# A change to a kernel

A Trainium2 kernel in Tile. Each change is traced through the code before it is run; then its result is given, and at the end why.

## The inputs

From the reference program:

~~~python
D_MODEL = 1024
BATCH = 1
SEQ = 512
DEPTH = 2
D_MIX = D_MODEL
ATTN_WIDTH = D_MIX // 2
ATTN_HEAD_DIM = 64
ATTN_HEADS = ATTN_WIDTH // ATTN_HEAD_DIM
DILATED_PATTERNS = ((128, 1), (512, 4), (2048, 16))
ROPE_THETA = 10000.0
MLSTM_WIDTH = D_MIX - ATTN_WIDTH
MLSTM_HEADS = 4
MLSTM_HEAD_DIM = MLSTM_WIDTH // MLSTM_HEADS
MLSTM_CHUNK = 128
MLSTM_CONV = 5
PROJ_COLS = 3 * ATTN_WIDTH + 4 * MLSTM_WIDTH + 4 * MLSTM_HEADS
D_FF = ((8 * D_MODEL // 3 + 255) // 256) * 256
FFN_CONV = 3
NORM_EPS = 1e-6
NEG_INF = -1e30
kernel_name = 'hybrid_dilated_attn_mlstm_convffn'
_drawn_inputs = setup_inputs
def setup_inputs(seed: int = 0) -> dict:
    key = jax.random.key(seed)
    ks = jax.random.split(key, 16)
    def nrm(k, shape, scale):
        return jax.random.normal(k, shape, jnp.float32) * scale
    base = jnp.stack([jnp.zeros((MLSTM_HEADS,), jnp.float32),
                      jnp.linspace(3.0, 6.0, MLSTM_HEADS, dtype=jnp.float32)], axis=0)
    gate_b = (nrm(ks[5], (DEPTH, 2, 2, MLSTM_HEADS), 0.1) + base[None, None]).reshape(DEPTH, 4 * MLSTM_HEADS)
    return {
        'x': nrm(ks[0], (BATCH, SEQ, D_MODEL), 1.0),
        'mix_pre_g': 1.0 + nrm(ks[1], (DEPTH, D_MODEL), 0.02),
        'w_in': nrm(ks[2], (DEPTH, D_MODEL, PROJ_COLS), D_MODEL ** -0.5),
        'mlstm_conv_w': nrm(ks[3], (DEPTH, MLSTM_CONV, 2 * MLSTM_WIDTH), MLSTM_CONV ** -0.5),
        'mlstm_conv_b': nrm(ks[4], (DEPTH, 2 * MLSTM_WIDTH), 0.02),
        'mlstm_gate_b': gate_b,
        'mlstm_head_g': 1.0 + nrm(ks[6], (DEPTH, MLSTM_WIDTH), 0.02),
        'w_out': nrm(ks[7], (DEPTH, D_MIX, D_MODEL), D_MIX ** -0.5),
        'mix_post_g': 1.0 + nrm(ks[8], (DEPTH, D_MODEL), 0.02),
        'ffn_pre_g': 1.0 + nrm(ks[9], (DEPTH, D_MODEL), 0.02),
        'w_up': nrm(ks[10], (DEPTH, D_MODEL, 2 * D_FF), D_MODEL ** -0.5),
        'ffn_conv_w': nrm(ks[11], (DEPTH, FFN_CONV, 2 * D_FF), FFN_CONV ** -0.5),
        'ffn_conv_b': nrm(ks[12], (DEPTH, 2 * D_FF), 0.02),
        'w_down': nrm(ks[13], (DEPTH, D_FF, D_MODEL), D_FF ** -0.5),
        'ffn_post_g': 1.0 + nrm(ks[14], (DEPTH, D_MODEL), 0.02),
    }
def setup_inputs(seed=0):
    import zlib
    import numpy as np
    out = dict(_drawn_inputs(seed))
    spreads = {}
    factors = {'mlstm_conv_b': 3.234, 'ffn_post_g': 3.52}
    for name, (base, spread) in spreads.items():
        noise = np.random.default_rng([zlib.crc32(name.encode()), seed]).standard_normal(out[name].shape)
        drawn = base * np.exp(spread * noise) if base else spread * noise
        out[name] = __import__('jax').numpy.asarray(drawn.astype(out[name].dtype))
    for name, factor in factors.items():
        out[name] = (out[name] * factor).astype(out[name].dtype)
    return out
~~~

## The kernel

This version passes the check below. Parts that the changes do not touch are left out, as marked.

~~~python
from collections import deque
from contextlib import ExitStack
import concourse.bass as bass
import concourse.tile as tile
from concourse import mybir
from concourse._compat import with_exitstack
F32 = mybir.dt.float32
F32R = mybir.dt.float32r
I32 = mybir.dt.int32
AF = mybir.ActivationFunctionType
ALU = mybir.AluOpType
AX = mybir.AxisListType
PSUM = bass.MemoryType.PSUM
P = 128
T = 512
D = 1024
KT = D // P
DEPTH = 2
NT = T // P
# ... lines 20 to 25 stand in the diff
_o = 0
for _n, _w in (("mix_pre", 8), ("mix_post", 8), ("ffn_pre", 8), ("ffn_post", 8), ("mcw", 40), ("mcb", 8),
               ("hg", 4), ("fcw", 132), ("fcb", 44), ("gb", 16)):
    PC[_n] = _o
    _o += _w
NPC = _o
CC = {}
_o = 0
for _n, _w in (("ident", 128), ("tri_f", 128), ("tri_b", 128), ("mask_f", 128), ("mask_b", 128),
               ("rowmask", 8), ("ind", 4), ("cos", 512), ("sin", 512), ("bias", 896)):
# ... lines 36 to 55 stand in the diff
        return pp.tile([P, T], F32, tag="t", bufs=2, name="t")
    def o_ps():
        return pp.tile([P, T], F32, tag="o", bufs=1, name="o")
# ... lines 59 to 92 stand in the diff
        nc.vector.tensor_scalar(t, prm[l][:, PC["hg"]:PC["hg"] + 4], 0.5, None, op0=ALU.mult)
# ... lines 94 to 100 stand in the diff
            plan.append(w_out[l, m])
        for m in range(44):
            plan.append(w_up[l, m])
        for m in range(8):
            plan += [w_down[l, m, :, 0:8, :], w_down[l, m, :, 8:16, :], w_down[l, m, :, 16:22, :]]
    raw_q = deque()
    ready = deque()
    nxt = [0, 0]
    def load_raw():
        i = nxt[0]
# ... lines 111 to 149 stand in the diff
        for _ in range(n if n is not None else 1 << 30):
            if next(gen, "end") == "end":
                return
    def rsqrt(ms, n):
        y = sm.tile([P, n], F32, tag=f"rs_y{n}", name="rs_y")
        a = sm.tile([P, n], F32, tag=f"rs_a{n}", name="rs_a")
        yi = y[:, :].bitcast(I32)
        nc.vector.tensor_scalar(yi, ms.bitcast(I32), 1, None, op0=ALU.logical_shift_right)
        nc.vector.tensor_scalar(yi, yi, -1.0, float(0x5F3759DF), op0=ALU.mult, op1=ALU.add)
        for _ in range(3):
            nc.vector.tensor_tensor(out=a, in0=y, in1=y, op=ALU.mult)
# ... lines 161 to 222 stand in the diff
            rt, row = pre_scale(sp)
# ... lines 224 to 230 stand in the diff
            for c in range(4):
                nc.tensor.transpose(gp[:, c * 32:(c + 1) * 32], gs[:, c * P:(c + 1) * P], ident[0:32, 0:32])
            gpv = gp[:, 0:P].rearrange("p (c g) -> p c g", c=4)
            G = mp.tile([P, 4, 16], F32, name="G")
            nc.scalar.copy(out=G, in_=gpv[:, :, 16:32])
            V = nc.vector
            V.tensor_tensor(out=G, in0=gpv[:, :, 0:16], in1=G, op=ALU.add)
            V.tensor_tensor(out=G, in0=G, in1=st["rt"][:, :].unsqueeze(2).broadcast_to([P, 4, 16]), op=ALU.mult)
# ... lines 239 to 241 left out
            fg, li = n32("fg"), n32("li")
            for d in range(2):
# ... lines 244 to 249 stand in the diff
            V.tensor_scalar(z, e, 2.0, None, op0=ALU.add)
            V.reciprocal(out=z, in_=z)
            V.tensor_tensor(out=z, in0=z, in1=e, op=ALU.mult)
            V.tensor_tensor(out=z2, in0=z, in1=z, op=ALU.mult)
            V.tensor_scalar(p_, z2, 1.0 / 17, None, op0=ALU.mult)
            for n in (15, 13, 11, 9, 7, 5, 3):
                V.scalar_tensor_tensor(out=p_, in0=p_, scalar=1.0 / n, in1=z2, op0=ALU.add, op1=ALU.mult)
            V.scalar_tensor_tensor(out=p_, in0=p_, scalar=1.0, in1=z, op0=ALU.add, op1=ALU.mult)
# ... lines 258 to 263 stand in the diff
            nc.tensor.matmul(out=bp[:, 16:32], lhsT=cc("tri_b"), rhs=fl[:, 16:32], start=True, stop=True)
            nc.tensor.matmul(out=bp[:, 32:64], lhsT=ones, rhs=fl, start=True, stop=True)
            bb = mp.tile([P, 64], F32, name="bb")
# ... lines 267 to 272 stand in the diff
            up = t_ps()
            nc.tensor.transpose(up[0:64, 0:P], U.rearrange("p d n -> p (d n)"), ident)
# ... lines 275 to 279 left out
            V.tensor_tensor_scan(out=cm[32:64, ::-1], data0=ut[32:64, ::-1], data1=ut[32:64, ::-1], initial=-3e38,
                                 op0=ALU.max, op1=ALU.max)
# ... lines 282 to 287 stand in the diff
            cml = cp[:, 0:64].rearrange("p (d n) -> p d n", d=2)
            cmt = cp[:, 64:128].rearrange("p (d n) -> p d n", d=2)
# ... lines 290 to 301 left out
            V.scalar_tensor_tensor(out=em, in0=em, scalar=-1.0, in1=bcum, op0=ALU.mult, op1=ALU.subtract)
            V.tensor_tensor(out=we, in0=U[:, :, 0:16], in1=ml, op=ALU.subtract)
            V.tensor_tensor(out=de, in0=mp16, in1=ml, op=ALU.subtract)
# ... lines 305 to 310 stand in the diff
            V.tensor_reduce(out=mpr, in_=dj, axis=AX.X, op=ALU.add)
            nm = mp.tile([64, P], F32, name="nm")
            V.tensor_scalar(nm, cm, mpr, -1.0, op0=ALU.max, op1=ALU.mult)
            gm = mp.tile([64, P], F32, name="gm")
            V.tensor_scalar(gm, nm, mpr, None, op0=ALU.add)
            bds = []
            for nme, src in (("bdm", nm), ("bdg", gm)):
# ... lines 318 to 335 stand in the diff
            w = lambda j: pr[:, PC["mcw"] + j * 8 + i:PC["mcw"] + j * 8 + i + 1]
            a = mp.tile([P, T], F32, tag="ca", name="ca")
            nc.scalar.activation(out=a, in_=u, func=AF.Identity, scale=w(2), bias=pr[:, PC["mcb"] + i:PC["mcb"] + i + 1])
            for j in (0, 1, 3, 4):
                s = j - 2
                o_, i_ = (slice(-s, T), slice(0, T + s)) if s < 0 else (slice(0, T - s), slice(s, T))
                nc.vector.scalar_tensor_tensor(out=a[:, o_], in0=u[:, i_], scalar=w(j), in1=a[:, o_],
                                               op0=ALU.mult, op1=ALU.add)
            nc.scalar.activation(out=u, in_=a, func=AF.Tanh, scale=0.5)
            r = mp.tile([P, T], F32, tag=name, name=name)
            nc.vector.scalar_tensor_tensor(out=r, in0=u, scalar=1.0, in1=a, op0=ALU.add, op1=ALU.mult)
            st[name] = r
        def tok_major(ps):
            vt = mp.tile([P, T], F32, tag="vt", name="vt")
            nc.scalar.copy(out=vt, in_=ps)
            tp = t_ps()
# ... lines 352 to 356 left out
        def mv_out(ps):
            v1 = mp.tile([P, 4, P + 1], F32, tag="v1", name="v1")
            nc.vector.tensor_tensor(out=v1[:, :, 0:P], in0=tok_major(ps), in1=rt_b(), op=ALU.mult)
# ... lines 360 to 379 stand in the diff
            for q in range(4):
                o_ = 32 * (q ^ 1)
                nc.scalar.copy(out=b[32 * q:32 * q + 32, :], in_=ps[o_:o_ + 32, :])
# ... lines 383 to 406 stand in the diff
                nc.vector.tensor_tensor_reduce(out=p_, in0=s, in1=biasT[:, o_:o_ + T], scale=-0.125, scalar=3e38,
                                               op0=ALU.add, op1=ALU.min, accum_out=mx)
# ... lines 409 to 413 left out
            def turn(p_, pt, qi):
                tp = t_ps()
# ... lines 416 to 418 left out
                hi = pt[0][:, :, qi * P:(qi + 1) * P]
# ... lines 420 to 424 left out
            for n, (a, qt) in enumerate(units):
# ... lines 426 to 429 left out
                if qt % 2 == 0:
                    pt = (mp.tile([P, 4, 2 * P], F32R, tag="pth", bufs=2, name="pth"),
                          mp.tile([P, 4, 2 * P], F32R, tag="ptl", bufs=2, name="ptl"))
# ... lines 433 to 445 stand in the diff
            em = st["em"].rearrange("p d n -> p (d n)")
            we, de = st["we"], st["de"]
            tp = t_ps()
# ... lines 449 to 452 left out
            for d in range(2):
                t = mp.tile([P, 3, P], F32, tag=f"kw{d}", name=f"kw{d}")
                wcol = we[:, d, h:h + 9:4]
                src = tv[:, 0:3, :] if d == 0 else tv[:, 3:0:-1, :]
# ... lines 457 to 477 left out
            sc = mp.tile([P, T], F32, tag="sc", name="sc")
            nc.scalar.activation(out=sc, in_=sp_, func=AF.Copy, scale=0.25 * KSC)
# ... lines 480 to 489 stand in the diff
                nc.vector.tensor_tensor(out=t, in0=t, in1=sc, op=ALU.mult)
# ... lines 491 to 497 stand in the diff
                Q.append(t)
                yield
            hs = mp.tile([P, 4, P], F32, tag="sc", name="hs")
            ssq = sm.tile([P, 4], F32, tag="ssq", name="ssq")
            for c in range(4):
# ... lines 503 to 514 left out
                nc.vector.scalar_tensor_tensor(out=r2, in0=dn, scalar=-1.0, in1=r2, op0=ALU.mult, op1=ALU.max)
                nc.vector.reciprocal(out=r2, in_=r2)
# ... lines 517 to 523 stand in the diff
            r = rsqrt(ssq[:, :], 4)
            nc.vector.tensor_tensor(out=hs, in0=hs, in1=r[:, :].unsqueeze(2).broadcast_to([P, 4, P]), op=ALU.mult)
# ... lines 526 to 612 stand in the diff
        def conv_out(ps, m, tag):
# ... lines 614 to 620 stand in the diff
            nc.vector.scalar_tensor_tensor(out=a[:, 0:T - 1], in0=u[:, 1:T], scalar=w(2), in1=a[:, 0:T - 1],
                                           op0=ALU.mult, op1=ALU.add)
            return a
        def unit(i, pg, pv):
# ... lines 625 to 628 left out
            hi = fp.tile([P, T], F32R, name=f"hh{i}")
            lo = fp.tile([P, T], F32R, name=f"hl{i}")
            nc.scalar.copy(out=hi, in_=v)
            lo_part(lo, v, hi)
# ... lines 633 to 680 stand in the diff
    c = np.zeros((P, NCC), f)
    def put(name, a):
# ... lines 683 to 689 left out
    rm = np.zeros((P, 8), f)
# ... lines 691 to 703 left out
    cos, sin = np.cos(ang).astype(f).T, np.sin(ang).astype(f).T
# ... lines 705 to 711 left out
def kernel(**inputs):
# ... lines 713 to 718 left out
    def tiles(w, cols):
        k, n = w.shape
        return w.reshape(k // P, P, n // cols, cols).transpose(2, 1, 0, 3)
    x = a["x"][0]
    xt = np.ascontiguousarray(x.T.reshape(KT, P, T).transpose(1, 0, 2))
    order = []
    for r in range(4):
        order += [12 + r, 16 + r, 20 + r, 24 + r, 8 + r, r, 4 + r]
    up_order = [m for i in range(FT) for m in (i, FT + i)]
    w_in = np.stack([tiles(a["w_in"][l][:, :3584], P)[order] for l in range(DEPTH)])
    w_g = np.stack([tiles(a["w_in"][l][:, 3584:], 16)[0] for l in range(DEPTH)])
    w_out = np.stack([tiles(a["w_out"][l], P) for l in range(DEPTH)])
    w_up = np.stack([tiles(a["w_up"][l], P)[up_order] for l in range(DEPTH)])
    w_down = np.stack([tiles(a["w_down"][l], P) for l in range(DEPTH)])
    par = []
    for l in range(DEPTH):
        cols = [feat(a[n][l]) for n in ("mix_pre_g", "mix_post_g", "ffn_pre_g", "ffn_post_g")]
# ... lines 736 to 738 left out
        par.append(np.concatenate(cols, axis=1))
    par = np.stack(par)
    nc = bacc.Bacc("TRN2", target_bir_lowering=False, num_devices=1)
    arrays, args = {}, []
    for name, v in (("xt", xt), ("w_in", w_in), ("w_g", w_g), ("w_out", w_out), ("w_up", w_up), ("w_down", w_down),
# ... lines 744 to 746 left out
        args.append(nc.dram_tensor(f"in_{name}", v.shape, mybir.dt.from_np(v.dtype), kind="ExternalInput").ap())
    args.append(nc.dram_tensor("out_0_dram", (P, KT, T), F32, kind="ExternalOutput").ap())
# ... lines 749 to 753 left out
~~~

## The check

Each version is built for the chip and then run in the instruction-level simulator with its race detector on. The run must end, and the outputs must be finite and agree with the reference within bounds. A version can fail by a data race, a semaphore race, a deadlock, NaN or inf, wrong values, a read of memory that it has not written, or a refusal by the build. The simulator fills memory that was never written with NaN and refuses most reads of bytes that still belong to an earlier tile. Tile gives a tile its slot at its first write; tiles of one tag take their slots in the order in which the code first writes them, while other ready work may be reordered; a deadlock over slots is found when the kernel is built.

## Change 1, to the kernel above

~~~diff
--- before.py
+++ after.py
@@ -20,6 +20,8 @@
 FF = 2816
 FT = FF // P
 EPS = 1e-6
+RAW = 3
+RING = 3
 HD = 128
 KSC = HD ** -0.5
 PC = {}
@@ -36,20 +38,24 @@
     CC[_n] = _o
     _o += _w
 NCC = _o
-NC0 = CC["cos"]
+NC0 = CC["tri_f"]
 @with_exitstack
 def tile_hybrid_block(ctx: ExitStack, tc: tile.TileContext, xt, w_in, w_g, w_out, w_up, w_down, par, cst, out):
     nc = tc.nc
     pool = lambda name, bufs=1, **kw: ctx.enter_context(tc.tile_pool(name=name, bufs=bufs, **kw))
     const = pool("const")
     base = pool("base")
-    wraw_p = pool("wraw", 3)
-    whi_p = pool("whi", 3)
-    wlo_p = pool("wlo", 3)
+    wraw_p = pool("wraw", RAW)
+    whi_p = pool("whi", RING)
+    wlo_p = pool("wlo", RING)
     sm = pool("sm", 2)
     pp = pool("pp", space=PSUM)
     def mm_ps():
         return pp.tile([P, T], F32, tag="mm", bufs=3, name="mm")
+    turn_ps = [0]
+    def mm4_ps():
+        turn_ps[0] += 1
+        return o_ps() if turn_ps[0] % 4 == 0 else mm_ps()
     def s_ps():
         return pp.tile([P, T], F32, tag="s", bufs=2, name="s")
     def t_ps():
@@ -59,34 +65,19 @@
     f32v = lambda ap: ap.bitcast(F32)
     def lo_part(dst, src, hi):
         nc.vector.tensor_tensor(out=dst, in0=src, in1=f32v(hi), op=ALU.subtract)
-    c0 = const.tile([P, NC0], F32, name="c0")
-    nc.sync.dma_start(out=c0, in_=cst[:, 0:NC0])
+    prm = [const.tile([P, NPC], F32, name=f"par{l}") for l in range(DEPTH)]
+    nc.scalar.dma_start(out=prm[0], in_=par[0])
     x = []
     for k in range(KT):
         xk = base.tile([P, T], F32, name=f"x{k}")
-        nc.sync.dma_start(out=xk, in_=xt[:, k, :])
+        nc.scalar.dma_start(out=xk, in_=xt[:, k, :])
         x.append(xk)
-    prm = []
-    for l in range(DEPTH):
-        t = const.tile([P, NPC], F32, name=f"par{l}")
-        nc.sync.dma_start(out=t, in_=par[l])
-        prm.append(t)
-    cc = lambda n, w=128: c0[:, CC[n]:CC[n] + w]
-    ident = cc("ident")
+    c0 = const.tile([P, NC0], F32, name="c0")
+    nc.scalar.dma_start(out=c0, in_=cst[:, 0:NC0])
+    nc.scalar.dma_start(out=prm[1], in_=par[1])
+    ident = c0
     ones = const.tile([P, P], F32, name="ones")
     nc.gpsimd.memset(ones, 1.0)
-    identr = const.tile([P, P], F32R, name="identr")
-    nc.vector.tensor_copy(out=identr, in_=ident)
-    maskr = []
-    for d in "fb":
-        t = const.tile([P, P], F32R, name=f"maskr_{d}")
-        nc.vector.tensor_copy(out=t, in_=cc(f"mask_{d}"))
-        maskr.append(t)
-    rowmask = cc("rowmask", 8)
-    sel = const.tile([P, 8, P], F32R, name="sel")
-    nc.vector.tensor_copy(out=sel, in_=rowmask.unsqueeze(2).broadcast_to([P, 8, P]))
-    ind = const.tile([P, 4, P], F32R, name="ind")
-    nc.vector.tensor_copy(out=ind, in_=cc("ind", 4).unsqueeze(2).broadcast_to([P, 4, P]))
     g05 = []
     for l in range(DEPTH):
         t = const.tile([P, 4], F32, name=f"g05_{l}")
@@ -94,7 +85,6 @@
         g05.append(t)
     plan = []
     for l in range(DEPTH):
-        plan.append(w_g[l])
         for m in range(28):
             plan.append(w_in[l, m])
         for m in range(8):
@@ -111,39 +101,55 @@
         if i >= len(plan):
             return
         nxt[0] += 1
-        _, nk, m = plan[i].shape
+        nk = plan[i].shape[1]
         raw = wraw_p.tile([P, 8, P], F32, tag="wraw", name="wraw")
-        nc.sync.dma_start(out=raw[:, 0:nk, 0:m], in_=plan[i])
-        raw_q.append((raw, nk, m))
-    def split_w():
+        nc.sync.dma_start(out=raw[:, 0:nk, :], in_=plan[i])
+        raw_q.append((raw, nk))
+    def split_w(alloc=None):
         if not raw_q:
-            return
-        raw, nk, m = raw_q.popleft()
-        hi = whi_p.tile([P, 8, P], F32R, tag="whi", name="whi")
-        lo = wlo_p.tile([P, 8, P], F32R, tag="wlo", name="wlo")
-        if m == 16:
-            nc.scalar.copy(out=hi[:, :, 0:16], in_=raw[:, :, 0:16])
-            lo_part(hi[:, :, 16:32], raw[:, :, 0:16], hi[:, :, 0:16])
-        else:
-            nc.scalar.copy(out=hi[:, 0:nk, :], in_=raw[:, 0:nk, :])
-            lo_part(lo[:, 0:nk, :], raw[:, 0:nk, :], hi[:, 0:nk, :])
-        ready.append((hi, lo))
+            return None
+        raw, nk = raw_q.popleft()
+        parts = {}
+        n = 8
+        k = 0
+        while k < nk:
+            if alloc is None:
+                hi = whi_p.tile([P, 8, P], F32R, tag="whi", name="whi")
+                lo = wlo_p.tile([P, 8, P], F32R, tag="wlo", name="wlo")
+            else:
+                hi, lo, n = alloc()
+            m = min(n, nk - k)
+            nc.scalar.copy(out=hi[:, 0:m, :], in_=raw[:, k:k + m, :])
+            lo_part(lo[:, 0:m, :], raw[:, k:k + m, :], hi[:, 0:m, :])
+            for j in range(m):
+                parts[k + j] = (hi[:, j, :], lo[:, j, :])
+            k += m
         load_raw()
+        return parts
+    wgs = {}
+    def load_gates(l):
+        graw = const.tile([P, KT, 16], F32, tag="graw", name="graw")
+        nc.sync.dma_start(out=graw, in_=w_g[l])
+        g = const.tile([P, KT, 32], F32R, tag="wg", name="wg")
+        nc.scalar.copy(out=g[:, :, 0:16], in_=graw)
+        lo_part(g[:, :, 16:32], graw, g[:, :, 0:16])
+        wgs[l] = g
+    load_gates(0)
     def take():
-        if not ready:
-            split_w()
-        return ready.popleft()
+        return ready.popleft() if ready else split_w()
     def prefetch(n):
         while len(ready) < n and raw_q:
-            split_w()
-    for _ in range(3):
+            ready.append(split_w())
+    for _ in range(RAW):
         load_raw()
-    def mac(ps, w, kk, rhs, first, last):
-        hi, lo = w
+    def mac(ps, w, kk, rhs, first, last, cols=None):
+        hi, lo = w[kk]
         rh, rl = rhs
-        nc.tensor.matmul(out=ps, lhsT=hi[:, kk, :], rhs=rh, start=first, stop=False)
-        nc.tensor.matmul(out=ps, lhsT=lo[:, kk, :], rhs=rh, start=False, stop=False)
-        nc.tensor.matmul(out=ps, lhsT=hi[:, kk, :], rhs=rl, start=False, stop=last)
+        if cols is not None:
+            rh, rl = rh[:, cols], rl[:, cols]
+        nc.tensor.matmul(out=ps, lhsT=hi, rhs=rh, start=first, stop=False)
+        nc.tensor.matmul(out=ps, lhsT=lo, rhs=rh, start=False, stop=False)
+        nc.tensor.matmul(out=ps, lhsT=hi, rhs=rl, start=False, stop=last)
     def run(gen, n=None):
         if gen is None:
             return
@@ -161,62 +167,137 @@
             nc.vector.scalar_tensor_tensor(out=a, in0=a, scalar=-0.5, in1=ms, op0=ALU.mult, op1=ALU.mult)
             nc.vector.scalar_tensor_tensor(out=y, in0=a, scalar=1.5, in1=y, op0=ALU.add, op1=ALU.mult)
         return y
-    def stat_add(sp, k, sq):
-        for t in range(NT):
-            nc.tensor.matmul(out=sp[:, k * NT + t:k * NT + t + 1], lhsT=sq[:, t * P:(t + 1) * P],
-                             rhs=ones[:, 0:1], start=True, stop=True)
-    def stat_rstd(sp):
-        ss = sm.tile([P, NT], F32, tag="ss", name="ss")
-        nc.vector.tensor_reduce(out=ss, in_=sp[:, 0:KT * NT].rearrange("p (k t) -> p t k", t=NT), axis=AX.X, op=ALU.add)
-        nc.vector.tensor_scalar(ss, ss, 1.0 / D, EPS, op0=ALU.mult, op1=ALU.add)
-        return rsqrt(ss[:, :], NT)
+    HW_ = T // 2
+    halves = [slice(0, HW_), slice(HW_, T)]
+    class Stats:
+        def __init__(self, own, tag):
+            self.own, self.tag = own, tag
+            self.acc = sm.tile([P, T], F32, tag="acc", name="acc")
+            self.sp = [None, None]
+            self.late = []
+        def add(self, src, n, hf):
+            cols = slice(0, T) if hf is None else halves[hf]
+            if n == 0:
+                nc.scalar.activation(out=self.acc[:, cols], in_=src, func=AF.Square)
+                return
+            if hf is None:
+                sq = sm.tile([P, T], F32, tag="sq", bufs=1, name="sq")
+            else:
+                tag = self.tag + ("l" if self.tag == "sqq" and n >= KT - self.own else "")
+                sq = sm.tile([P, HW_], F32, tag=tag, bufs=2, name=tag)
+            nc.scalar.activation(out=sq, in_=src, func=AF.Square)
+            if n < KT - self.own:
+                nc.gpsimd.tensor_tensor(out=self.acc[:, cols], in0=self.acc[:, cols], in1=sq, op=ALU.add)
+            else:
+                for h in ((0, 1) if hf is None else (hf,)):
+                    self.late.append((h, n, sq if hf is not None else sq[:, halves[h]]))
+        def flush(self):
+            for h, n, sq in self.late:
+                if n == KT - self.own:
+                    self.sp[h] = t_ps()
+                if n == KT - 1:
+                    self.sums(h, 0, self.acc[:, halves[h]])
+                self.sums(h, n - KT + self.own + 1, sq)
+            self.late = []
+        def sums(self, h, i, a):
+            for t in range(2):
+                nc.tensor.matmul(out=self.sp[h][:, i * 2 + t:i * 2 + t + 1], lhsT=a[:, t * P:(t + 1) * P],
+                                 rhs=ones[:, 0:1], start=True, stop=True)
+        def rstd(self, hf):
+            ss = sm.tile([P, 2], F32, tag="ss", bufs=4, name="ss")
+            nc.vector.tensor_reduce(out=ss, in_=self.sp[hf][:, 0:2 * (self.own + 1)].rearrange("p (i t) -> p t i", t=2),
+                                    axis=AX.X, op=ALU.add)
+            nc.vector.tensor_scalar(ss, ss, 1.0 / D, EPS, op0=ALU.mult, op1=ALU.add)
+            return rsqrt(ss[:, :], 2)
     def row_of(r):
-        dg = sm.tile([P, NT, P], F32, tag="dg", bufs=1, name="dg")
-        for t in range(NT):
+        dg = sm.tile([P, 2, P], F32, tag="dg", bufs=1, name="dg")
+        for t in range(2):
             nc.vector.tensor_scalar(dg[:, t, :], ident, r[:, t:t + 1], None, op0=ALU.mult)
         ps = s_ps()
-        nc.tensor.matmul(out=ps, lhsT=ones, rhs=dg.rearrange("p t n -> p (t n)"), start=True, stop=True)
-        return ps
-    def square(src):
-        sq = sm.tile([P, T], F32, tag="sq", name="sq")
-        nc.scalar.activation(out=sq, in_=src, func=AF.Square)
-        return sq
-    def act_parts(k, tags=("xh", "xl")):
-        hi = base.tile([P, T], F32R, tag=f"{tags[0]}{k}", name="ah")
-        lo = base.tile([P, T], F32R, tag=f"{tags[1]}{k}", name="al")
+        nc.tensor.matmul(out=ps[:, 0:HW_], lhsT=ones, rhs=dg.rearrange("p t n -> p (t n)"), start=True, stop=True)
+        return ps[:, 0:HW_]
+    def act_parts(k):
+        hi = base.tile([P, T], F32R, tag=f"xh{k}", name="ah")
+        lo = base.tile([P, T], F32R, tag=f"xl{k}", name="al")
         return hi, lo
-    def pre_operand(l, k, gname, sp):
-        g = prm[l][:, PC[gname] + k:PC[gname] + k + 1]
-        hi, lo = act_parts(k)
-        nc.scalar.activation(out=hi, in_=x[k], func=AF.Copy, scale=g)
-        nc.vector.scalar_tensor_tensor(out=lo, in0=x[k], scalar=g, in1=f32v(hi), op0=ALU.mult, op1=ALU.subtract)
-        stat_add(sp, k, square(x[k]))
-        return hi, lo
-    def pre_scale(sp):
-        r = stat_rstd(sp)
-        ps = row_of(r)
+    def pre_operand(g, k, ops, st, hf):
+        cols = slice(0, T) if hf is None else halves[hf]
+        hi, lo = ops[k][0][:, cols], ops[k][1][:, cols]
+        xk = x[k][:, cols]
+        nc.scalar.activation(out=hi, in_=xk, func=AF.Copy, scale=g)
+        nc.vector.scalar_tensor_tensor(out=lo, in0=xk, scalar=g, in1=f32v(hi), op0=ALU.mult, op1=ALU.subtract)
+        st.add(xk, k, hf)
+    def pre_scale(st):
+        rt = sm.tile([P, NT], F32, tag="rt", name="rt")
         row = base.tile([P, T], F32, tag="prow", name="prow")
-        nc.scalar.copy(out=row, in_=ps)
-        return r, row
-    def post_and_pre(l, mg, sp, gname, nl, ngname, final=False):
-        r = stat_rstd(sp)
-        row = row_of(r)
-        sp2 = t_ps()
-        ops = []
-        for k in range(KT):
-            g = prm[l][:, PC[gname] + k:PC[gname] + k + 1]
-            nc.vector.scalar_tensor_tensor(out=mg[k], in0=mg[k], scalar=g, in1=row, op0=ALU.mult, op1=ALU.mult)
-            nc.vector.tensor_tensor(out=x[k], in0=x[k], in1=mg[k], op=ALU.add)
-            if final:
-                nc.sync.dma_start(out=out[:, k, :], in_=x[k])
-            else:
-                ops.append(pre_operand(nl, k, ngname, sp2))
-        return ops, sp2
-    def mixer(l, xp, sp, mp):
+        st.flush()
+        for hf in range(2):
+            r = st.rstd(hf)
+            nc.vector.tensor_copy(out=rt[:, 2 * hf:2 * hf + 2], in_=r)
+            nc.scalar.copy(out=row[:, halves[hf]], in_=row_of(r))
+        return rt, row
+    class Post:
+        def __init__(self, l, gname, nl, ngname, own):
+            self.l, self.gname, self.nl, self.ngname = l, gname, nl, ngname
+            self.final = nl >= DEPTH
+            self.mg = [None] * KT
+            self.st = Stats(own, "sqp")
+            self.ops = {}
+            self.st2 = None
+        def finish(self, hf):
+            cols = halves[hf]
+            with tc.high_priority():
+                row = row_of(self.st.rstd(hf))
+            if not self.final and hf == 0:
+                self.st2 = Stats(1, "sqq")
+            for k in range(KT):
+                c = PC[self.gname] + k
+                m = self.mg[k][:, cols]
+                nc.vector.scalar_tensor_tensor(out=m, in0=m, scalar=prm[self.l][:, c:c + 1], in1=row, op0=ALU.mult, op1=ALU.mult)
+                e = nc.gpsimd if k % 2 else nc.vector
+                e.tensor_tensor(out=x[k][:, cols], in0=x[k][:, cols], in1=m, op=ALU.add)
+                if self.final:
+                    nc.sync.dma_start(out=out[:, k, cols], in_=x[k][:, cols])
+                else:
+                    if hf == 0:
+                        self.ops[k] = act_parts(k)
+                    c = PC[self.ngname] + k
+                    pre_operand(prm[self.nl][:, c:c + 1], k, self.ops, self.st2, hf)
+    def first_group(ws, pss, xp, extra=None):
+        for hf in range(2):
+            cols = halves[hf]
+            for k in range(KT):
+                if extra is not None:
+                    extra(k, cols)
+                for w, ps in zip(ws, pss):
+                    mac(ps[:, cols], w, k, xp[k], k == 0, k == KT - 1, cols)
+    def last_tiles(ws, kts, act, post, n0):
+        for hf in range(2):
+            for i, w in enumerate(ws):
+                ps = mm4_ps()
+                n = len(kts)
+                for j, k in enumerate(kts):
+                    mac(ps[:, 0:HW_], w, k, act[k], j == 0, j == n - 1, halves[hf])
+                with tc.high_priority():
+                    nc.scalar.copy(out=post.mg[n0 + i][:, halves[hf]], in_=ps[:, 0:HW_])
+                    post.st.add(ps[:, 0:HW_], n0 + i, hf)
+                    post.st.flush()
+            post.finish(hf)
+    def mixer(l, xp, sp, mp, post):
         pr = prm[l]
         tb = mp.tile([P, NCC - NC0], F32, name="tb")
         nc.sync.dma_start(out=tb, in_=cst[:, NC0:NCC])
-        cosr, sinr, biasT = tb[:, 0:T], tb[:, T:2 * T], tb[:, 2 * T:2 * T + 896]
+        cc = lambda n, w=128: tb[:, CC[n] - NC0:CC[n] - NC0 + w]
+        cosr, sinr, biasT, rowmask = cc("cos", T), cc("sin", T), cc("bias", 896), cc("rowmask", 8)
+        identr = mp.tile([P, P], F32R, name="identr")
+        nc.vector.tensor_copy(out=identr, in_=ident)
+        maskr = []
+        for d in "fb":
+            t = mp.tile([P, P], F32R, name=f"maskr_{d}")
+            nc.vector.tensor_copy(out=t, in_=cc(f"mask_{d}"))
+            maskr.append(t)
+        ind = mp.tile([P, 4, P], F32R, tag="ind", name="ind")
+        nc.vector.tensor_copy(out=ind, in_=cc("ind", 4).unsqueeze(2).broadcast_to([P, 4, P]))
         st = {}
         cat = {}
         def scale_ready():
@@ -224,7 +305,7 @@
             nc.vector.tensor_tensor(out=cosr, in0=cosr, in1=row, op=ALU.mult)
             nc.vector.tensor_tensor(out=sinr, in0=sinr, in1=row, op=ALU.mult)
             st["rt"], st["row"] = rt, row
-        def gates_out(ps):
+        def gates(ps):
             gs = mp.tile([32, T], F32, tag="vt", name="gs")
             nc.scalar.copy(out=gs, in_=ps[0:32, :])
             gp = t_ps()
@@ -244,6 +325,7 @@
                 src = G if d == 0 else G[:, ::-1, :]
                 V.tensor_copy(out=li[:, d], in_=src[:, :, d * 8:d * 8 + 4])
                 V.tensor_copy(out=fg[:, d], in_=src[:, :, d * 8 + 4:d * 8 + 8])
+            yield
             e, z, z2, p_ = n32("ge"), n32("gz"), n32("gz2"), n32("gp")
             nc.scalar.activation(out=e, in_=fg, func=AF.Abs)
             nc.scalar.activation(out=e, in_=e, func=AF.Exp, scale=-1.0)
@@ -258,6 +340,7 @@
             V.tensor_scalar(fg, fg, 0.0, None, op0=ALU.min)
             lf = n32("lf")
             V.scalar_tensor_tensor(out=lf, in0=p_, scalar=-2.0, in1=fg, op0=ALU.mult, op1=ALU.add)
+            yield
             bp = t_ps()
             fl = lf.rearrange("p d j h -> p (d j h)")
             nc.tensor.matmul(out=bp[:, 0:16], lhsT=cc("tri_f"), rhs=fl[:, 0:16], start=True, stop=True)
@@ -267,6 +350,7 @@
             V.tensor_copy(out=bb, in_=bp[:, 0:64])
             bcum = bb[:, 0:32].rearrange("p (d n) -> p d n", d=2)
             blast = bb[:, 32:64].rearrange("p (d j h) -> p d j h", d=2, j=4)
+            yield
             U = mp.tile([P, 2, 32], F32, name="U")
             nc.gpsimd.memset(U, 0.0)
             V.tensor_tensor(out=U[:, :, 0:16], in0=li.rearrange("p d j h -> p d (j h)"), in1=bcum, op=ALU.subtract)
@@ -282,6 +366,7 @@
             dgm = mp.tile([64, 64], F32, name="dgm")
             V.tensor_scalar(dgm[0:32, :], ident[0:32, 0:64], cm[0:32, P - 1:P], None, op0=ALU.mult)
             V.tensor_scalar(dgm[32:64, :], ident[32:64, 0:64], cm[32:64, 0:1], None, op0=ALU.mult)
+            yield
             cp = t_ps()
             nc.tensor.matmul(out=cp[:, 0:64], lhsT=ones[0:64, :], rhs=dgm, start=True, stop=True)
             nc.tensor.transpose(cp[:, 64:128], cm, ident[0:64, 0:64])
@@ -305,6 +390,7 @@
             nc.scalar.activation(out=ex, in_=ex, func=AF.Exp)
             V.tensor_scalar(we, we, 0.5 * KSC, None, op0=ALU.mult)
             st["em"], st["we"], st["de"] = em, we, de
+            yield
             mpr = mp.tile([64, 1], F32, name="mpr")
             dj = mp.tile([64, 64], F32, name="dj")
             V.tensor_tensor(out=dj, in0=ident[0:64, 0:64], in1=mv[0:64].rearrange("p d n -> p (d n)"), op=ALU.mult)
@@ -318,18 +404,17 @@
                 full = mp.tile([64, 4, P], F32, tag="cu", name="bdfull")
                 V.tensor_tensor(out=full, in0=src[:, :].unsqueeze(1).broadcast_to([64, 4, P]), in1=f32v(ind[0:64]),
                                 op=ALU.mult)
-                bd = mp.tile([P, 4, P], F32R, name=nme)
+                bd = mp.tile([P, 4, P], F32R, tag=nme, name=nme)
                 nc.scalar.copy(out=bd[0:64], in_=full)
                 lo_part(bd[64:128], full, bd[0:64])
                 bds.append(bd)
             st["bdm"], st["bdg"] = bds
+            yield
             uu = mp.tile([P, P], F32R, name="uu")
             nc.scalar.copy(out=uu[0:64, :], in_=ut)
             lo_part(uu[64:128, :], ut, uu[0:64, :])
-            lu = mp.tile([P, 8, P], F32R, name="lu")
-            for i in range(8):
-                V.tensor_scalar(lu[:, i, :], f32v(uu[:, :]), rowmask[:, i:i + 1], None, op0=ALU.mult)
-            st["lu"] = lu
+            st["uu"] = uu
+            yield
         def conv_out(ps, i, name):
             u = mp.tile([P, T], F32, tag="cu", name="cu")
             nc.vector.tensor_tensor(out=u, in0=ps, in1=st["row"], op=ALU.mult)
@@ -360,20 +445,20 @@
             nc.gpsimd.memset(v1[:, :, P:P + 1], 1.0)
             st["v1"] = v1
         def mo_out(ps, h):
-            sg = mp.tile([P, T], F32, tag="sg", name="sg")
+            sg = mp.tile([P, T], F32, tag="cu", name="sg")
             nc.vector.tensor_tensor(out=sg, in0=ps, in1=st["row"], op=ALU.mult)
             nc.scalar.activation(out=sg, in_=sg, func=AF.Tanh, scale=0.5)
             nc.vector.tensor_scalar(sg, sg, 1.0, g05[l][:, h:h + 1], op0=ALU.add, op1=ALU.mult)
-            st["sg"] = sg
+            nc.vector.tensor_tensor(out=cat[4 + h], in0=cat[4 + h], in1=sg, op=ALU.mult)
         def av_out(ps):
             v = tok_major(ps)
             f = mp.tile([P, 4, P], F32, tag="vt", name="vf")
             nc.vector.tensor_tensor(out=f, in0=v, in1=rt_b(), op=ALU.mult)
-            vh = mp.tile([P, 4, P], F32R, tag="vh", name="vh")
-            vl = mp.tile([P, 4, P], F32R, tag="vl", name="vl")
-            nc.scalar.copy(out=vh, in_=f)
-            lo_part(vl, f, vh)
-            st["av"] = (vh, vl)
+            vs = mp.tile([P, 4, 2, 2, 64], F32R, tag="vs", name="vs")
+            fv = f.rearrange("p c (a e) -> p c a e", a=2)
+            nc.scalar.copy(out=vs[:, :, :, 0, :], in_=fv)
+            lo_part(vs[:, :, :, 1, :], fv, vs[:, :, :, 0, :])
+            st["av"] = vs
         def rot_out(ps, name):
             a = mp.tile([P, T], F32, tag="ca", name="ra")
             b = mp.tile([P, T], F32, tag="cu", name="rb")
@@ -383,24 +468,33 @@
             nc.vector.tensor_tensor(out=a, in0=ps, in1=cosr, op=ALU.mult)
             nc.vector.tensor_tensor(out=b, in0=b, in1=sinr, op=ALU.mult)
             nc.vector.tensor_tensor(out=a, in0=a, in1=b, op=ALU.add)
-            hi = mp.tile([P, T], F32R, tag=name + "h", name=name + "h")
-            lo = mp.tile([P, T], F32R, tag=name + "l", name=name + "l")
-            nc.scalar.copy(out=hi, in_=a)
-            lo_part(lo, a, hi)
-            st[name] = (hi, lo)
+            A_, B_ = slice(0, 64), slice(64, 128)
+            t = [mp.tile([P, T], F32R, tag=name + i, name=name + i) for i in "01"]
+            nc.scalar.copy(out=t[0][A_], in_=a[A_])
+            nc.scalar.copy(out=t[1][B_], in_=a[B_])
+            if name == "aq":
+                lo_part(t[0][B_], a[A_], t[0][A_])
+                lo_part(t[1][A_], a[B_], t[1][B_])
+                st[name] = t
+            else:
+                lo = mp.tile([P, T], F32R, tag="ak2", name="ak2")
+                nc.gpsimd.tensor_copy(out=t[0][B_], in_=f32v(t[0][A_]))
+                nc.gpsimd.tensor_copy(out=t[1][A_], in_=f32v(t[1][B_]))
+                lo_part(lo[A_], a[A_], t[0][A_])
+                lo_part(lo[B_], a[B_], t[1][B_])
+                st[name] = (t, lo)
         def new_cat(k):
             cat[k] = mp.tile([P, T], F32, tag=f"cat{k}", name=f"cat{k}")
             return cat[k]
         def attn(hp):
-            (qh, ql), (kh, kl), (vh, vl) = st["aq"], st["ak"], st["av"]
+            qs2, (kh, kl), vs = st["aq"], st["ak"], st["av"]
             ct = new_cat(hp)
             def scores(a, qt):
                 r = slice(64 * a, 64 * a + 64)
                 qs = slice(qt * P, (qt + 1) * P)
                 s = s_ps()
-                nc.tensor.matmul(out=s, lhsT=qh[r, qs], rhs=kh[r, :], start=True, stop=False)
-                nc.tensor.matmul(out=s, lhsT=ql[r, qs], rhs=kh[r, :], start=False, stop=False)
-                nc.tensor.matmul(out=s, lhsT=qh[r, qs], rhs=kl[r, :], start=False, stop=True)
+                nc.tensor.matmul(out=s, lhsT=qs2[a][:, qs], rhs=kh[a], start=True, stop=False)
+                nc.tensor.matmul(out=s, lhsT=qs2[a][r, qs], rhs=kl[r, :], start=False, stop=True)
                 p_ = mp.tile([P, T], F32, tag="p", bufs=2, name="p")
                 mx = sm.tile([P, 1], F32, tag="mx", bufs=4, name="mx")
                 o_ = 384 - qt * P
@@ -433,13 +527,17 @@
                 turn(cur, pt, qt % 2)
                 yield
                 if qt % 2 == 1:
-                    o = o_ps()
-                    f = slice(64 * a, 64 * a + 64)
-                    for kk in range(4):
-                        nc.tensor.matmul(out=o[0:64, 0:256], lhsT=vh[:, kk, f], rhs=pt[0][:, kk, :], start=(kk == 0), stop=False)
-                        nc.tensor.matmul(out=o[0:64, 0:256], lhsT=vl[:, kk, f], rhs=pt[0][:, kk, :], start=False, stop=False)
-                        nc.tensor.matmul(out=o[0:64, 0:256], lhsT=vh[:, kk, f], rhs=pt[1][:, kk, :], start=False, stop=(kk == 3))
-                    nc.scalar.copy(out=ct[f, (qt - 1) * P:(qt + 1) * P], in_=o[0:64, 0:256])
+                    if qt == 1:
+                        o = o_ps()
+                    ov = o[:, (qt - 1) * P:(qt + 1) * P]
+                    for i in range(2):
+                        for kk in range(4):
+                            nc.tensor.matmul(out=ov, lhsT=vs[:, kk, a].rearrange("p i e -> p (i e)"), rhs=pt[i][:, kk, :],
+                                             start=(i == 0 and kk == 0), stop=(i == 1 and kk == 3))
+                    if qt == 3:
+                        ol = mp.tile([64, T], F32, tag="vt", name="ol")
+                        nc.scalar.copy(out=ol, in_=o[64:128, :])
+                        nc.vector.tensor_tensor(out=ct[64 * a:64 * a + 64, :], in0=o[0:64, :], in1=ol, op=ALU.add)
                     yield
         def mlstm(h):
             q2, k2, v1 = st["mq"], st["mk"], st["v1"]
@@ -480,10 +578,14 @@
             yield
             W, Q = [], []
             for d in range(2):
-                i = d * 4 + h
+                rm = rowmask[:, d * 4 + h:d * 4 + h + 1]
+                lu = mp.tile([P, P], F32R, tag="lu", bufs=2, name="lu")
+                nc.vector.tensor_scalar(lu, f32v(st["uu"][:, :]), rm, None, op0=ALU.mult)
+                sel = mp.tile([P, P], F32R, tag="sel", bufs=2, name="sel")
+                nc.scalar.copy(out=sel, in_=rm.broadcast_to([P, P]))
                 ep = s_ps()
-                nc.tensor.matmul(out=ep, lhsT=st["lu"][:, i, :], rhs=ind.rearrange("p c t -> p (c t)"), start=True, stop=False)
-                nc.tensor.matmul(out=ep, lhsT=sel[:, i, :], rhs=st["bdm"].rearrange("p c t -> p (c t)"), start=False, stop=False)
+                nc.tensor.matmul(out=ep, lhsT=lu, rhs=ind.rearrange("p c t -> p (c t)"), start=True, stop=False)
+                nc.tensor.matmul(out=ep, lhsT=sel, rhs=st["bdm"].rearrange("p c t -> p (c t)"), start=False, stop=False)
                 nc.tensor.matmul(out=ep, lhsT=identr, rhs=maskr[d][:, :].unsqueeze(1).broadcast_to([P, 4, P]), start=False, stop=True)
                 t = mp.tile([P, T], F32, tag=f"W{d}", name=f"W{d}")
                 nc.scalar.activation(out=t, in_=ep, func=AF.Exp)
@@ -491,7 +593,7 @@
                 W.append(t)
                 yield
                 gp_ = s_ps()
-                nc.tensor.matmul(out=gp_, lhsT=sel[:, i, :], rhs=st["bdg"].rearrange("p c t -> p (c t)"), start=True, stop=True)
+                nc.tensor.matmul(out=gp_, lhsT=sel, rhs=st["bdg"].rearrange("p c t -> p (c t)"), start=True, stop=True)
                 t = mp.tile([P, T], F32, tag=f"Q{d}", name=f"Q{d}")
                 nc.scalar.activation(out=t, in_=gp_, func=AF.Exp)
                 nc.vector.scalar_tensor_tensor(out=t, in0=t, scalar=0.5, in1=q2, op0=ALU.mult, op1=ALU.mult)
@@ -517,7 +619,7 @@
                 nc.scalar.activation(out=hs[:, c, :], in_=nv[:, 0, 0:P], func=AF.Copy, scale=r2[:, 0:1])
                 nc.vector.scalar_tensor_tensor(out=hs[:, c, :], in0=nv[:, 1, 0:P], scalar=r2[:, 1:2], in1=hs[:, c, :],
                                                op0=ALU.mult, op1=ALU.add)
-                jk = sm.tile([P, P], F32, tag="jk", name="jk")
+                jk = mp.tile([P, P], F32, tag="jk", name="jk")
                 nc.scalar.activation(out=jk, in_=hs[:, c, :], func=AF.Square, accum_out=ssq[:, c:c + 1])
                 yield
             nc.vector.tensor_scalar(ssq, ssq, 1.0 / HD, EPS, op0=ALU.mult, op1=ALU.add)
@@ -526,87 +628,114 @@
             tp = t_ps()
             for c in range(4):
                 nc.tensor.transpose(tp[:, c * P:(c + 1) * P], hs[:, c, :], ident)
-            nc.vector.tensor_tensor(out=new_cat(4 + h), in0=tp, in1=st["sg"], op=ALU.mult)
-            yield
-        A = M = None
+            nc.scalar.copy(out=new_cat(4 + h), in_=tp)
+            yield
         gps = mm_ps()
-        wg, _ = take()
-        wq = take()
-        wk = take()
-        qp, kp = mm_ps(), mm_ps()
-        for k in range(KT):
-            nc.tensor.matmul(out=gps[0:32, :], lhsT=wg[:, k, 0:32], rhs=xp[k][0], start=(k == 0), stop=False,
+        wg = wgs[l]
+        ws = [take(), take()]
+        pss = [mm_ps(), mm_ps()]
+        def gate_macs(k, cols):
+            nc.tensor.matmul(out=gps[0:32, cols], lhsT=wg[:, k, 0:32], rhs=xp[k][0][:, cols], start=(k == 0), stop=False,
                              skip_group_check=True)
-            nc.tensor.matmul(out=gps[0:16, :], lhsT=wg[:, k, 0:16], rhs=xp[k][1], start=False, stop=(k == KT - 1),
-                             skip_group_check=True)
-            mac(qp, wq, k, xp[k], k == 0, k == KT - 1)
-            mac(kp, wk, k, xp[k], k == 0, k == KT - 1)
-        prefetch(2)
+            nc.tensor.matmul(out=gps[0:16, cols], lhsT=wg[:, k, 0:16], rhs=xp[k][1][:, cols], start=False,
+                             stop=(k == KT - 1), skip_group_check=True)
+        first_group(ws, pss, xp, gate_macs)
+        prefetch(RING - 1)
         scale_ready()
-        gates_out(gps)
         def proj():
             w = take()
-            prefetch(2)
+            prefetch(RING - 1)
             ps = mm_ps()
             for k in range(KT):
                 mac(ps, w, k, xp[k], k == 0, k == KT - 1)
             return ps
+        A, M = None, gates(gps)
+        run(M, 1)
         for r in range(4):
-            conv_out(qp if r == 0 else proj(), r, "mq")
+            conv_out(pss[0] if r == 0 else proj(), r, "mq")
+            run(M, 3 if r == 0 else None)
             run(A, 5)
-            conv_out(kp if r == 0 else proj(), 4 + r, "mk")
+            conv_out(pss[1] if r == 0 else proj(), 4 + r, "mk")
+            run(M)
             run(A, 5)
             mv_out(proj())
+            M = mlstm(r)
             run(A, 5)
-            M = mlstm(r)
-            mo_out(proj(), r)
-            run(M, 4)
+            run(M, 3)
+            ps = proj()
             run(A)
-            av_out(proj())
-            run(M, 4)
+            av_out(ps)
+            run(M, 3)
             rot_out(proj(), "aq")
-            run(M, 4)
+            run(M, 2)
             rot_out(proj(), "ak")
-            run(M)
+            run(M, 3)
             A = attn(r)
+            run(A, 1)
+        for r in range(4):
+            run(M, 1)
+            run(A, 3)
+            ps = proj()
+            if r == 3:
+                run(M)
+            mo_out(ps, r)
         cp = {}
+        cat_tags = {0: ("mq", "mk"), 1: ("W0", "Q0"), 2: ("W1", "Q1"), 4: ("bdm", "bdg"), 5: ("vt", "ca"), 6: ("v1", "sc"),
+                    7: ("cu", "ind"), 3: ("aq0", "aq1")}
         def cat_parts(k):
-            hi, lo = act_parts(k)
+            hi, lo = (mp.tile([P, T], F32R, tag=t, name="cp") for t in cat_tags[k])
             nc.scalar.copy(out=hi, in_=cat[k])
             lo_part(lo, cat[k], hi)
             cp[k] = (hi, lo)
-        order = [4, 5, 6, 7, 0, 1, 2, 3]
+        order = [0, 1, 2, 4, 5, 6, 7, 3]
         for k in order[:7]:
             cat_parts(k)
-        mg, spm = [], t_ps()
+        def new_mg(m):
+            post.mg[m] = mp.tile([P, T], F32, tag=f"cat{m}", name=f"mg{m}")
+            return post.mg[m]
         def wo_done(m, ps):
-            t = mp.tile([P, T], F32, tag=f"cat{m}", name=f"mg{m}")
-            nc.scalar.copy(out=t, in_=ps)
-            mg.append(t)
-            stat_add(spm, m, square(t))
+            nc.scalar.copy(out=new_mg(m), in_=ps)
+            post.st.add(ps, m, None)
         G = 3
         ws = [take() for _ in range(G)]
         pss = [mm_ps() for _ in range(G)]
         for n, k in enumerate(order[:7]):
             for w, ps in zip(ws, pss):
                 mac(ps, w, k, cp[k], n == 0, False)
-            run(A, 3)
+            run(A, 2)
         run(A)
         cat_parts(order[7])
         for m in range(G):
             mac(pss[m], ws[m], order[7], cp[order[7]], False, True)
-        prefetch(2)
+        prefetch(RING - 1)
         for m in range(G):
             wo_done(m, pss[m])
-        for m in range(G, KT):
+        def late_place():
+            return (mp.tile([P, 8, P], F32R, tag="pth", bufs=2, name="pth"),
+                    mp.tile([P, 8, P], F32R, tag="ptl", bufs=2, name="ptl"), 8)
+        ws = []
+        for m in range(G, KT - 2):
             w = take()
-            prefetch(2)
             ps = mm_ps()
+            left = KT - 3 - m
+            if left >= RING - 1:
+                prefetch(RING - 1)
+            elif not ws:
+                prefetch(left)
+                ws = [split_w(late_place) for _ in range(2)]
+                prefetch(RING - 1)
+            else:
+                prefetch(RING - 1)
             for n, k in enumerate(order):
                 mac(ps, w, k, cp[k], n == 0, n == KT - 1)
             wo_done(m, ps)
-        return mg, spm
-    def ffn(l, xp, sp, fp):
+        prefetch(RING)
+        for m in (KT - 2, KT - 1):
+            new_mg(m)
+        last_tiles(ws, order, cp, post, KT - 2)
+    def ffn(l, xp, sp, fp, post):
+        if l + 1 < DEPTH:
+            load_gates(l + 1)
         pr = prm[l]
         st = {}
         hp = []
@@ -614,7 +743,7 @@
             u = fp.tile([P, T], F32, tag="u", bufs=2, name="u")
             nc.vector.tensor_tensor(out=u, in0=ps, in1=st["row"], op=ALU.mult)
             w = lambda j: pr[:, PC["fcw"] + j * 44 + m:PC["fcw"] + j * 44 + m + 1]
-            a = fp.tile([P, T], F32, tag=tag, bufs=2, name=tag)
+            a = fp.tile([P, T], F32, tag=tag, bufs=2 if tag == "cg" else 1, name=tag)
             nc.scalar.activation(out=a, in_=u, func=AF.Identity, scale=w(1), bias=pr[:, PC["fcb"] + m:PC["fcb"] + m + 1])
             nc.vector.scalar_tensor_tensor(out=a[:, 1:T], in0=u[:, 0:T - 1], scalar=w(0), in1=a[:, 1:T],
                                            op0=ALU.mult, op1=ALU.add)
@@ -633,48 +762,65 @@
             hp.append((hi, lo))
         G = 3
         ws = [take() for _ in range(G)]
-        pss = [mm_ps() for _ in range(G)]
-        for k in range(KT):
-            for w, ps in zip(ws, pss):
-                mac(ps, w, k, xp[k], k == 0, k == KT - 1)
+        pss = [mm4_ps() for _ in range(G)]
+        first_group(ws, pss, xp)
+        prefetch(RING - 1)
         _, st["row"] = pre_scale(sp)
-        prefetch(2)
         for m in range(G, 2 * FT):
             if m == G:
                 unit(0, pss[0], pss[1])
             w = take()
-            prefetch(2)
-            ps = mm_ps()
+            prefetch(RING - 1)
+            ps = mm4_ps()
             for k in range(KT):
                 mac(ps, w, k, xp[k], k == 0, k == KT - 1)
             pss.append(ps)
             if m % 2:
                 unit(m // 2, pss[m - 1], pss[m])
-        mg, spm = [], t_ps()
+        fg_tags = ["u", "u", "cg", "cg", "cv", "fg5", "fg6", "prow"]
+        nb = {"u": 2, "cg": 2}
         for m in range(KT):
-            ps = mm_ps()
-            k = 0
-            for nk in (8, 8, 6):
+            pl = base if fg_tags[m] == "prow" else fp
+            post.mg[m] = pl.tile([P, T], F32, tag=fg_tags[m], bufs=nb.get(fg_tags[m], 1), name=f"fg{m}")
+        slots = [0, 1, 2, 3, 6, 7]
+        def late_place():
+            k = slots.pop(0)
+            return (base.tile([P, 4, P], F32R, tag=f"xh{k}", name="wlh"), base.tile([P, 4, P], F32R, tag=f"xl{k}", name="wll"), 4)
+        last = {}
+        for m in range(KT - 1):
+            ps = mm4_ps()
+            for c in range(3):
                 w = take()
-                prefetch(2)
-                for kk in range(nk):
-                    mac(ps, w, kk, hp[k], k == 0, k == FT - 1)
-                    k += 1
-            t = base.tile([P, T], F32, tag=f"xl{m}", name=f"fg{m}")
-            nc.scalar.copy(out=t, in_=ps)
-            mg.append(t)
-            stat_add(spm, m, square(t))
-        return mg, spm
-    prefetch(3)
-    sp = t_ps()
-    xp = [pre_operand(0, k, "mix_pre", sp) for k in range(KT)]
+                left = 3 * (KT - 2 - m) + 2 - c
+                if left >= RING - 1 or last:
+                    prefetch(RING - 1)
+                else:
+                    prefetch(left)
+                    for i in range(3):
+                        for k, v in split_w(late_place).items():
+                            last[8 * i + k] = v
+                    prefetch(RING - 1)
+                for k in range(8 * c, min(8 * c + 8, FT)):
+                    mac(ps, w, k - 8 * c, hp[k], k == 0, k == FT - 1)
+            nc.scalar.copy(out=post.mg[m], in_=ps)
+            post.st.add(ps, m, None)
+        prefetch(RING)
+        last_tiles([last], range(FT), hp, post, KT - 1)
+    prefetch(RING)
+    sp = Stats(1, "sqq")
+    xp = {}
+    for k in range(KT):
+        xp[k] = act_parts(k)
+        pre_operand(prm[0][:, PC["mix_pre"] + k:PC["mix_pre"] + k + 1], k, xp, sp, None)
     for l in range(DEPTH):
         with tc.tile_pool(name=f"mix{l}", bufs=1) as mp:
-            mg, spm = mixer(l, xp, sp, mp)
-            xp, sp = post_and_pre(l, mg, spm, "mix_post", l, "ffn_pre")
+            post = Post(l, "mix_post", l, "ffn_pre", 2)
+            mixer(l, xp, sp, mp, post)
+            xp, sp = post.ops, post.st2
         with tc.tile_pool(name=f"ffn{l}", bufs=1) as fp:
-            mg, spm = ffn(l, xp, sp, fp)
-            xp, sp = post_and_pre(l, mg, spm, "ffn_post", l + 1, "mix_pre", final=(l == DEPTH - 1))
+            post = Post(l, "ffn_post", l + 1, "mix_pre", 1)
+            ffn(l, xp, sp, fp, post)
+            xp, sp = post.ops, post.st2
 def _constants():
     import numpy as np
     f = np.float32
~~~

### Trace

1. Hunks in order.
 - Constants: `RAW`, `RING` = 3. `NC0 = CC["tri_f"]` = 128, so c0 holds only the identity.
 - Pools: `mm4_ps` alternates tags mm and o.
 - Loads: par, x and c0 move to the scalar queue. identr, maskr and ind move into mp; the large sel goes away.
 - Weights: `w_g` leaves `plan`; `load_gates` fills graw and wg. `split_w` takes an allocator and returns per-k pairs.
 - Statistics: class `Stats` (acc, sq, sqq, sqql, sqp, t banks), half-row `rstd`, `pre_scale`, class `Post`, `first_group`, `last_tiles`.
 - Gates: now a generator with yields; lu and sel are made per head and direction.
 - Attention: stacked operands vs, aq0/aq1, ak0/ak1/ak2; o spans both qt pairs; ol uses tag vt.
 - Projection loop: `mo_out` leaves the loop over r and runs four times at the end.
 - w_out: cat parts reuse tags; late weights go into pth/ptl.
 - ffn: cv has one buffer; outputs sit in u, cg, cv, fg5, fg6, prow; late weights go into xh/xl.
 - Driver: Post objects replace `post_and_pre`.

2. PSUM. Tags mm 3, s 2, t 2, o 1 make 8 banks. `mm4_ps` gives o on every fourth call. The first mixer's `last_tiles` makes 4 calls, so ffn starts with calls 5, 6, 7 in mm and m = 3 takes call 8 in o. At m = 3, `unit(0, pss[0], pss[1])` is written before the new bank. At most three outputs are live, so this closes.

3. Stats, mixer, own = 2. n = 0 writes acc; n = 1..5 add on GpSimd, whose operands acc and sq are both SBUF. n = 6, hf = 0: `self.sp[h] = t_ps()` and `sums(0, 1, sq)` fills columns 2, 3. n = 7: acc goes to columns 0, 1 and sq to 4, 5. `rstd` reads 0:6, all written. With own = 1 it reads 0:4, also written. Each column is its own `start=True, stop=True` matmul, so clearing the bank's bits loses no partial sum; the Trainium skill (PSUM) says only bits are cleared, not data.

4. acc has two slots in sm. In `finish(0)`, st2's acc is first written while post.st's acc is still needed for half 1. The older acc was last read in `pre_scale`. Two live tiles fit two slots.

5. Weight ring. At start `prefetch(3)` fills three slots. The mixer takes two, runs `first_group`, then `prefetch(2)` leaves one old tile and one new one, whose slot was freed by those matmuls. w_out m = 3: ready is [5th, 6th tile], that is m = 4, 5. m = 4: `left` = 1, `prefetch(1)` adds nothing, two splits into pth/ptl take m = 6, 7, and `prefetch(2)` adds up tile 0. m = 5 follows normally. The late pth tile is `[P, 8, P]`, the same 4096 bytes as `[P, 4, 2P]`.

6. ffn late weights: nk = 8, 8, 6 with four rows per allocation makes 2 + 2 + 2 = 6 pairs, and `slots = [0, 1, 2, 3, 6, 7]` has six. Does `finish(0)` block on them? For layer 0, `act_parts(0)` wants tag xh0, held until the half-1 matmuls of `last_tiles` finish. Those matmuls read only hp, the late weights and a PSUM tile, none of which depends on the new xh0. Other ready work may be reordered, so no cycle follows.

7. Attention arithmetic. `vs[:, kk, a]` is 2 × 64 columns, hi then lo, so o rows 0:64 hold the hi part and 64:128 the lo part, over pt[0] and pt[1]. `ol` copies rows 64:128 to partitions 0:64, and the add reads one PSUM and one SBUF tensor. The skill's PSUM page allows at most one PSUM tensor input for VectorE, so this is legal. Scores: aq0 holds qh in 0:64 and ql in 64:128; ak0 holds kh in both halves; the second matmul adds qh·kl on the 64 rows of head a. For a = 1 the halves are swapped consistently.

8. cat tags. `cat_parts(5)` takes tag vt, and `attn(3)` writes ol in vt. Could the last ol come after cp[5], which lives to the end of w_out, while cp[3] waits for that ol? Before the cat parts A has advanced 1 + 4·3 = 13 times. The printed yields are 8 after `turn` and 4 after the o work, 12 in all, so the generator would already be at its end. Lines inside its loop (426 to 429) and just before it (420 to 424) are left out and could hold further yields; the printed count closes this, with some doubt.

9. Space in ffn, per partition: hh/hl 90112, u 4096, cg 4096, cv 2048, fg5 and fg6 4096, base 51200, weights 36864, const about 5100, sm about 14300. That is about 211.9 thousand bytes against about 208 KiB. The same estimate for the earlier version gives nearly the same figure. unit's left-out lines prevent an exact total, so no refusal is shown.

10. Weight order against consumers. `plan` still appends `w_in[l, m]` for m = 0..27, and `take` pops in that order. The host builds w_in with `order += [12 + r, 16 + r, 20 + r, 24 + r, 8 + r, r, 4 + r]`, and no hunk touches `kernel`. The old loop consumed mq, mk, mv, mo, av, aq, ak, which matches. The new loop consumes, for each r, mq, mk, mv, then `ps = proj()` into `av_out`, then aq, ak; mo only afterwards.
 Does anything reorder the list? The plan hunk only removes `w_g`.
 - r = 0: tiles 12, 16, 20 reach mq, mk, mv correctly. The fourth tile, 24 (the output gate), goes to `av_out`; tile 8 (attention values) goes to aq; tile 0 (queries) goes to ak.
 - r = 1: it begins with list position 6, tile 4 (keys), as mq; then 13 and 17 follow as mk and mv.
 - r = 3: it starts at position 18, tile 10, as mq.
 - The four mo calls take positions 24..27, tiles 27, 11, 3, 7. Only 27 is a gate tile, and it serves r = 0.
 The count, 24 + 4 = 28, still matches, so nothing runs out and nothing hangs; the roles are permuted.

11. Would this be non-finite? Every tile is a projection of the same normalised x with weights of the same scale. Attention is shifted through its maximum, and mLSTM keeps its stabiliser and reciprocal bound. The results stay finite but are those of another network, in both layers. RMS norms do not undo a permutation of q, k, v and gate.

12. Weighing. The order mismatch is certain on every schedule and shows as finite wrong outputs. A slot cycle over vt or a tight space total would come earlier, at the build, but the printed lines do not show either. The forecast is wrong values, because `order` in `kernel` still interleaves 24 + r after 20 + r while `mo_out` moved to the end.

Verdict before the run: it gives wrong values (chance of passing: 4 in 100).

### Result

The version deadlocked.

~~~text
DeadlockException: Deadlock detected!
Tile whi_3037 (needed by I-3039, InstTensorCopy from kernel.py::122) is waiting for a slot of tag 'whi' (without tag= or offset=, a tile's tag is its name) of pool 'whi' (bufs=3); all of that tag's slots are held by whi_2759, whi_2825, whi_2889.
Tile wraw_3041 (needed by I-3042, InstDMACopy from kernel.py::106) is waiting for a slot of tag 'wraw' (without tag= or offset=, a tile's tag is its name) of pool 'wraw' (bufs=3); all of that tag's slots are held by wraw_2763, wraw_2829, wraw_2893.
Tile ol_2994 (needed by I-2995, InstTensorCopy from kernel.py::539) is waiting for a slot of tag 'vt' of pool 'mix0' (bufs=1); all of that tag's slots are held by cp_2877.
If the tiles on a line above must be live at the same time, raise bufs= for their tag or give some of them another tag.
  line 895, in kernel: with tile.TileContext(nc) as tc:
~~~

## Trying a fix

`ol_2994` wants the single `vt` slot of `mix0`, held by `cp_2877`, which `cat_parts(5)` wrote through the new `cat_tags`. Before the cat parts `attn(3)` is advanced 1 + 4 * 3 = 13 times; likely left-out yields keep it unfinished. cp[5] lives to the end of w_out; those matmuls need cp[3], which needs cat[3], which needs `ol`: a cycle. The three `whi` tiles are the w_out weights waiting on cp[3]; `wraw` waits behind their splits. The new line giving `ol` the tag `vt` set this off. It needs a slot that no cat part holds: `sq` in `sm` is 2048 bytes and idle here, while every 2048-byte mlstm tag is already taken. Step 10's fault is also mended: `order` must put the four gate tiles last.

~~~diff
--- before.py
+++ after.py
@@ -536,5 +536,5 @@
                                              start=(i == 0 and kk == 0), stop=(i == 1 and kk == 3))
                     if qt == 3:
-                        ol = mp.tile([64, T], F32, tag="vt", name="ol")
+                        ol = sm.tile([64, T], F32, tag="sq", bufs=1, name="ol")
                         nc.scalar.copy(out=ol, in_=o[64:128, :])
                         nc.vector.tensor_tensor(out=ct[64 * a:64 * a + 64, :], in0=o[0:64, :], in1=ol, op=ALU.add)
@@ -870,5 +870,6 @@
     order = []
     for r in range(4):
-        order += [12 + r, 16 + r, 20 + r, 24 + r, 8 + r, r, 4 + r]
+        order += [12 + r, 16 + r, 20 + r, 8 + r, r, 4 + r]
+    order += [24, 25, 26, 27]
     up_order = [m for i in range(FT) for m in (i, FT + i)]
     w_in = np.stack([tiles(a["w_in"][l][:, :3584], P)[order] for l in range(DEPTH)])
~~~

The `sq` tile kept for n = 7 is read by `flush` before attention, and `wo_done` writes `sq` only after `run(A)`, so `ol` waits on nothing later; no space is added. The list keeps 24 + 4 = 28 tiles, in the order of the `proj` calls. What remains is what the deadlock hid: the slots of the late weights and left-out lines. None shows a fault in the printed code, so passing is more likely than not. Chance of passing: 77 in 100.

The patched version passed the check.

The pass confirms that the build no longer deadlocks and that the outputs agree; it was not run on a chip. The patch cures the fault, and `ol` now shares the one `sq` slot. Neither hunk ran alone. "`wraw` waits behind their splits" is loose enough to mislead: the three held `whi` tiles are already split, and the raw tiles wait on the split that wants `whi_3037`. The try guessed at left-out yields; the message settles that `ol_2994` waited for a slot that `cp_2877` held, but the lines that keep `attn(3)` unfinished are not printed.

## Why change 1 failed

The rule is that a tile takes its slot at its first write and keeps it through its last use. Before the change the cat parts lay in the `xh` and `xl` tags of `base`, and `attn` copied PSUM straight into `ct`.

The second rule: `take` pops by position, so the host's `order` must follow the `proj` calls. Earlier, `mo_out` stood fourth in both.

On a chip. The build stops while the instructions are being ordered, so no program exists and nothing reaches a chip.

The trace in hindsight. Step 8 went wrong. It named the exact pair and asked the right question, then closed it with "12 in all, so the generator would already be at its end", a minimum taken from two visible yields. The printed code argued against that. After the cat parts the loop still makes 7 calls of `run(A, 2)` and one `run(A)`, and `cat_parts(order[7])` stands after them, as it must if `attn(3)` is unfinished. The old w_out loop likewise allowed 7 × 3 = 21 steps. Step 12 then ranked this below the weight order.

Step 10's fault is real by its indices, though no run showed it: the first build stopped too early, and the patched version mends both faults at once. Step 9 gave no figures for its claim that the earlier version's space total is nearly the same, but the diff bears it out: about 8200 bytes leave `const`, about 6100 come to `sm` and 2048 to the ffn pool. The patched version builds, so the total fits.

To carry over. When a change gives the last free slot of a tag to a long-lived tile while a generator that also writes that tag is still being advanced, check whether releasing the tile needs the generator's result; treat later `run` calls on that generator as evidence that it has not ended.
